# A change to a kernel

A Trainium2 kernel in raw Bass. Each change is traced through the code before it is run; then its result is given, and at the end why.

## The inputs

From the reference program:

~~~python
D_MODEL = 2048
BATCH = 1
SEQ = 256
DEPTH = 1
CHUNK = 64
EPS = 1e-6
S5_GROUPS = 32
S5_GROUP_DIM = 16
S5_WIDTH = S5_GROUPS * S5_GROUP_DIM
S5_STATE = 64
S5_DT_MIN = 1e-3
S5_DT_MAX = 1e-1
HG_HEADS = 6
HG_DK = 128
HG_DV = 128
HG_KEY_WIDTH = HG_HEADS * HG_DK
HG_WIDTH = HG_HEADS * HG_DV
ML_HEADS = 4
ML_DH = 192
ML_WIDTH = ML_HEADS * ML_DH
ML_CONV = 4
MIX_WIDTH = S5_WIDTH + HG_WIDTH + ML_WIDTH
N_BRANCH = 3
FFN_DIM = 5632
FFN_CONV = 3
IN_WIDTHS = (S5_WIDTH,
             HG_KEY_WIDTH, HG_KEY_WIDTH,
             HG_WIDTH, HG_WIDTH,
             ML_WIDTH, ML_WIDTH, ML_WIDTH,
             ML_HEADS, ML_HEADS,
             N_BRANCH * D_MODEL)
IN_TOTAL = 12040
_first_inputs = first_inputs
_narrow_inputs = first_inputs
MLA_HEADS = 8
Q_LORA = 512
KV_LORA = 512
QK_NOPE = 128
QK_ROPE = 64
V_DIM = 128
ROPE_THETA = 10000.0
Q_BLOCK = 128
DIL_HEADS = 8
DIL_DIM = 128
DIL_PATTERNS = ((128, 1), (512, 4), (2048, 16))
DIL_BLOCK = 64
N_BRANCH_2 = 2
def setup_inputs(seed=0):
    out = dict(first_inputs(seed))
    for name, value in second_inputs(seed + 1).items():
        if name != "x":
            out[name + "_2"] = value
    return out
def setup_inputs(seed=0):
    import zlib
    import numpy as np
    out = dict(_drawn_inputs(seed))
    spreads = {}
    factors = {'g_mix_2': 8.0,
     'b_gate_2': 8.0,
     'g_cq_2': 8.0,
     'w_uq_2': 8.0,
     'g_ckv_2': 8.0,
     'w_ukv_2': 6.286,
     'g_q_nope_2': 8.0,
     'g_q_rope_2': 8.0,
     'g_k_nope_2': 8.0,
     'g_k_rope_2': 8.0,
     'g_q_dil_2': 64.0,
     'g_k_dil_2': 64.0,
     'w_o_mla_2': 6.285,
     'g_ffn_2': 29.765}
    for name, (base, spread) in spreads.items():
        noise = np.random.default_rng([zlib.crc32(name.encode()), seed]).standard_normal(out[name].shape)
        drawn = base * np.exp(spread * noise) if base else spread * noise
        out[name] = __import__('jax').numpy.asarray(drawn.astype(out[name].dtype))
    for name, factor in factors.items():
        out[name] = (out[name] * factor).astype(out[name].dtype)
    return out
~~~

## The kernel

This version passes the check below. Parts that the changes do not touch are left out, as marked.

~~~python
from contextlib import ExitStack
import numpy as np
import concourse.bass as bass
from concourse import mybir
F32 = mybir.dt.float32
R32 = mybir.dt.float32r
I32 = mybir.dt.int32
ALU = mybir.AluOpType
ACT = mybir.ActivationFunctionType
AX = mybir.AxisListType
P = 128
T = 256
# ... lines 13 to 25 left out
ML = 4
# ... lines 27 to 33 left out
SPLIT_UP = 34
HEADS = 8
ROW_PICK = 33
# ... lines 37 to 70 left out
    for first, last, at in ((0, 20, 62), (20, 38, 28), (38, 46, 82), (46, 48, 90)):
# ... lines 72 to 78 left out
        self.sem, self.base, self.i, self.per, self.k = sem, 0, None, 0, 0
# ... lines 80 to 99 left out
        before, free = self.consumed[s].value(), self.drained[s].value()
# ... lines 101 to 127 left out
    def skip_tokens(self, groups, first=False):
# ... lines 129 to 133 left out
def build(nc, t, out):
    with ExitStack() as ctx:
        def sb(name, shape, dt=F32):
            return ctx.enter_context(nc.sbuf_tensor(name, shape, dt))
        def alias(name, base, shape, at=0, more=0):
            return nc.alloc_sbuf_tensor_at(name, shape, R32, offset=base + at * T * 4 + more)
# ... lines 140 to 145 left out
        cst = sb("cst", [P, 3, P])
# ... lines 147 to 153 left out
        rows_r = nc.alloc_sbuf_tensor_at("rows_r", [P, T], R32, offset=nc.sbuf_base - S5_STEPS * 2 * S5_STATES * 4)
# ... lines 155 to 159 left out
        ARENA = (nc.sbuf_bytes_remaining - PICKS * 4 - 64) // 4 // 16 * 16
        arena = sb("arena", [P, ARENA])
        arena_base = nc.sbuf_base - ARENA * 4
        pick = sb("pick", [P, PICKS])
        row_sign, row_where = pick[:, 3 * ROW_PICK:3 * ROW_PICK + 1], pick[:, 3 * ROW_PICK + 1:]
        row_sel = ctx.enter_context(nc.sbuf_tensor("row_sel", [P, HEADS], R32))
# ... lines 166 to 168 left out
        w_low = alias("w_low", ring_base, [P, RING, UNIT])
        w_high = alias("w_high", arena_base, [P, RING, UNIT], 94, W_SHIFT)
        mix_high, mix_low = (alias(f"mix_{n}", arena_base, [P, KT, T], a) for n, a in (("high", 46), ("low", 62)))
        in2_early = alias("in2_early", hT_base, [P, 8, 2, T])
        in2_mid = alias("in2_mid", arena_base, [P, 3, 2, T], 88)
        in2_next = alias("in2_next", arena_base, [P, 1, 2, T], 127)
        in2_late = alias("in2_late", arena_base, [P, KT - LATE, 2, T], 0)
# ... lines 176 to 178 left out
        out_both = alias("out_both", arena_base, [P, 2, KT, T], 46)
        out_high, out_low = out_both[:, 0], out_both[:, 1]
        y_high, y_low = alias("y_high", arena_base, [P, 12, T], 4), alias("y_low", arena_base, [P, M_TILES, T], 0)
        u_high = alias("u_high", arena_base, [P, S5_TILES, T], 127)
        h_high, h_low = alias("h_high", arena_base, [P, KT, T], 46), alias("h_low", hT_base, [P, KT, T])
        half_raw = ring[:, 0:2].rearrange("p s (q c) -> p (s q) c", c=HALF)
        half_low = alias("half_low", ring_base, [P, RING, HALF])
        half_high = alias("half_high", ring_base, [P, RING, HALF], 2 * UNIT // T)
        y2_all, y2_band = alias("y2_all", arena_base, [P, HEADS, T], 0), alias("y2_band", arena_base, [P, HEADS, T], 26)
        y2_low = alias("y2_low", arena_base, [P, 26, T], 0)
        up_early, up_late = alias("up_early", hT_base, [P, 8, 2, T]), alias("up_late", arena_base, [P, 8, 2, T], 78)
        ups = [part[:, k] for part in (up_early, up_late) for k in range(8)]
        acts_both = alias("acts_both", arena_base, [P, 2, FF_TILES, T], 0)
# ... lines 192 to 194 left out
        W = 94 * T
        CONV, CA, QH, KH = tiles(78 * T, 6), MT[:, CX0:CX0 + 6], tiles(W + 6 * T, 6), tiles(W + 12 * T, 6)
        rows = arena[0:ML, W + 18 * T:W + 24 * T].rearrange("p (k t) -> p k t", t=T)
# ... lines 198 to 223 left out
        QN, QR, KN = tiles(0, 8), tiles(127 * T, 4), tiles(78 * T, 8)
        VM = arena[:, 86 * T:94 * T].rearrange("p (b h c) -> p b h c", b=TB, c=P)
        SQE, MSE, RSE = tiles(78 * T, 8), tiles(86 * T, 1), tiles(87 * T, 1)
        SQ, MS, RS = tiles(94 * T, 8), tiles(102 * T, 8), tiles(110 * T, 8)
        band = tiles(118 * T, 6)
        CQ, CKV, KR = P2[:, 0:4], P2[:, 4:8], P2[:, 8:10]
        QD, KD = P2[:, 10:18], P2[:, 18:26]
        OA = P2[:, 0:8]
        ES = [SQ[:, 0:2], SQ[:, 2:4]]
        PS = [SQ[:, 4:6], SQ[:, 6:8]]
        BS = [RS[:, 4:6], RS[:, 6:8]]
        bank = [ctx.enter_context(nc.psum_tensor(f"bank{i}", [P, 2, T], F32)) for i in range(4)]
        late = ctx.enter_context(nc.psum_tensor("late", [P, 4, 2, T], F32))
        bank += [late[:, i] for i in range(4)]
        bank_row = [b[:].rearrange("p a t -> p (a t)") for b in bank]
        def sem(name):
            return ctx.enter_context(nc.semaphore(name))
# ... lines 241 to 254 left out
        norm_mean, norm_rooted, norm_done = sem("norm_mean"), sem("norm_rooted"), sem("norm_done")
        norm_rows, norm_spread = sem("norm_rows_ready"), sem("norm_rows_spread")
# ... lines 257 to 289 left out
        raw_squared, raw_summed = sem("raw_squared"), sem("raw_squares_summed")
        acts_rounded, acts_lowered = sem("acts_rounded"), sem("acts_lowered")
        last_acts_lowered = sem("last_acts_lowered")
        down_drained = [sem(f"down_drained{b}") for b in range(2)]
        at_scored, at_max, at_exp, at_p = sem("at_scored"), sem("at_max"), sem("at_exp"), sem("at_p")
# ... lines 295 to 301 stand in the diff
            return vec[0:rows_, c:c + 1]
        def all_tiles(sq, n):
            return [[(ones[:], sq[:, k]) for k in range(n)]]
        def picked(h, part=0):
            c = ROW_PICK * part + 1 - h // 4
# ... lines 307 to 313 stand in the diff
        X_NORM = dict(src=xT, ms=xms, rs=xrs, groups=[None], n=D)
        NORMS = [
            X_NORM,
            dict(src=HH, sq=MSQ, rows=ML, n=ML_DH, groups=[
                [(picked(h, 1 + a // 64 if b - a < P else 0), MSQ[:, k]) for k, a, b, _ in PIECES[h]]
                for h in range(ML)]),
            dict(src=HO, sq=HSQ, rows=HG, groups=each_tile(HSQ, HG), n=P),
            X_NORM,
            X_NORM,
            X_NORM,
            dict(src=CQ, sq=SQE[:, 0:4], ms=MSE, rs=RSE, groups=all_tiles(SQE[:, 0:4], 4), n=512),
# ... lines 325 to 334 stand in the diff
        ]
        N_CQ, N_CKV, N_QD, N_KD, N_KR, N_QR, N_QN, N_KN = range(6, 14)
        SCORES, TURNED, OUTPUT = [2, 3, 0], 6, 7
        def latent_banks(j):
            return 0 if j % 2 == 0 else 2
        @block.sync
        def _(sp):
# ... lines 342 to 345 left out
            def load(src, cols=UNIT):
# ... lines 347 to 349 left out
                sp.dma_start(ring[:, s, 0:cols], src).then_inc(landed[s], 16)
            def stream(src, rounds, cols=UNIT):
                with sp.Fori(0, rounds) as i:
                    units.enter(i, drained=0)
                    for j in range(RING):
                        load(src[i * RING + j], cols)
# ... lines 356 to 366 left out
            sp.dma_start(cst[:], t["cst"]).then_inc(cst_landed, 16)
# ... lines 368 to 374 left out
            def load_half(src, cols=HALF, after=None):
# ... lines 376 to 381 left out
                sp.dma_start(half_raw[:, s, 0:cols], src).then_inc(half_landed[s], 16)
            def load_gate(c):
                m, n = gate_of(c)
                for half in range(2):
                    load_half(t["w_gates"][KT * m + n][:, half * HALF:(half + 1) * HALF])
            for part in range(2):
                for half in range(2):
                    c = slice(half * 4 * ML_DH, (half + 1) * 4 * ML_DH)
# ... lines 390 to 396 left out
            sp.wait_ge(norm_done, 3)
# ... lines 398 to 406 left out
            def load_over(src, after):
# ... lines 408 to 411 left out
                sp.dma_start(ring[:, s], src).then_inc(landed[s], 16)
# ... lines 413 to 428 left out
            sp.dma_start(band, t["band"]).then_inc(band_landed, 16)
# ... lines 430 to 444 left out
        def _(pe):
# ... lines 446 to 450 left out
            def mm(o, lhsT, rhs, first=True, last=True):
                return nc.tensor.matmul(o, lhsT, rhs, start=first, stop=last)
# ... lines 453 to 520 left out
            def tokens(odd, high, low):
# ... lines 522 to 524 left out
                for q, kept in enumerate(units.token_flags(odd)):
                    s, _, _, _, _ = units.next(kept, True)
                    pe.wait_ge(lowered[s], units.lowered[s].value())
                    for b in range(TB):
                        o, tok = bank_row[banks[b]], slice(b * P, (b + 1) * P)
                        for j in range(4):
                            k, c = 4 * q + j, slice(512 * j, 512 * (j + 1))
# ... lines 532 to 556 left out
            def sum_squares():
# ... lines 558 to 561 left out
                if "rows" in n:
                    heads, pieces = len(n["groups"]), len(n["groups"][0])
                    for k in range(pieces):
                        for h in range(heads):
                            one, sq = n["groups"][h][k]
                            q = 32 * (h % 4)
                            last = mm(bank[4][q:q + 32, 0], one, sq, k == 0 and h < 4,
# ... lines 569 to 571 left out
                for g, parts in enumerate(n["groups"]):
                    for k, (one, sq) in enumerate(parts):
                        last = mm(bank[4 + g // 2][:, g % 2], one, sq, k == 0, k == len(parts) - 1)
                last.then_inc(norm_summed, 1)
            casts = [0]
            def spread_rows():
                rows_ = NORMS[norm[0] - 1]["rows"]
                casts[0] += 1
                pe.wait_ge(norm_rows, casts[0])
# ... lines 581 to 586 stand in the diff
            def banks_back():
                pe.wait_ge(norm_mean, norm[0])
            def turn_factor(factor):
                for b in range(TB):
                    c = slice(b * ML, (b + 1) * ML)
                    last = mm(bank[RING + 1][:, 1, c], factor[0:ML, b * P:(b + 1) * P], ident[0:ML, 0:ML])
                last.then_inc(factor_turned, 1)
            def down(m):
                pe.wait_ge(acts_lowered, SPLIT_UP * (m + 1))
                with pe.Fori(0, 8) as i:
# ... lines 597 to 599 left out
                    for b in range(2):
                        pe.wait_ge(down_drained[b], down_free[b].value())
                        down_free[b].add()
                        for q in range(4):
                            s, _, _, _, _ = units.next(False, split=True)
                            pe.wait_ge(lowered[s], units.lowered[s].value())
                            for k in range(DOWN):
# ... lines 607 to 611 left out
                                c = slice(k * P, (k + 1) * P)
# ... lines 613 to 633 left out
            pe.wait_ge(norm_done, 1)
# ... lines 635 to 777 left out
            pe.wait_ge(norm_done, 3)
# ... lines 779 to 836 left out
            banks_back()
# ... lines 838 to 840 left out
            for g in range(GATES2):
                unit_split(project_pairs(in2))
                if g in (4, 10):
                    banks_back()
# ... lines 845 to 852 left out
            def latent(src):
                def body(s, at):
                    for o in range(4):
                        for k in range(4):
                            c = (o * 4 + k) * P
                            last = mm(bank[at + o // 2][:, o % 2], ring[:, s, c:c + P], src[:, k], k == 0, k == 3)
# ... lines 859 to 873 left out
                pe.wait_ge(landed[s], there)
                body(s, at).then_inc(consumed[s], 1)
            pe.wait_ge(norm_done, N_CKV + 1)
            banks_back()
            latent_unit(0, latent(CQ))
# ... lines 879 to 886 stand in the diff
                if i >= 3:
                    pe.wait_ge(at_exp, i - 2)
                if h == HEADS:
                    pe.wait_ge(norm_done, N_KD + 1)
                if h == 0:
                    pe.wait_ge(norm_done, N_KN + 1)
                    pe.wait_ge(key_turned, 1)
# ... lines 894 to 903 stand in the diff
            def output(i):
                h = HEAD_ORDER[i]
                pe.wait_ge(at_pt, i + 1)
                if i:
                    pe.wait_ge(at_kept, i)
# ... lines 909 to 934 left out
            for i in range(2 * HEADS):
# ... lines 936 to 948 left out
                if i == 0:
                    pe.wait_ge(norm_done, N_KN + 1)
                for b in range(TB):
                    for c in range(TB):
                        last = nc.tensor.transpose(bank[TURNED][:, c, b * P:(b + 1) * P],
                                                   ES[i % 2][:, b, c * P:(c + 1) * P], ident)
# ... lines 955 to 972 left out
        def _(act):
# ... lines 974 to 977 left out
            def link(ins):
                ins.then_inc(act_chain, 1)
                chain.add()
                act.wait_ge(act_chain, chain.value())
# ... lines 982 to 998 left out
            def round_weights(cols):
                s, there, _, _, _ = ahead.next(False, split=True)
                act.wait_ge(landed[s], there)
                A(w_high[:, s, 0:cols], ring[:, s, 0:cols], ACT.Copy).then_inc(rounded[s], 1)
# ... lines 1003 to 1008 left out
            def tokens(dst, g, split, factor=None, first=False):
# ... lines 1010 to 1016 left out
                for b in range(TB):
                    A(dst[:, b, 4 * g:4 * g + 4].rearrange("p h c -> p (h c)"), bank_row[banks[b]],
                      ACT.Copy, scale=1.0 if factor is None else factor[:, b, 0:1]).then_inc(drained[banks[b]], 1)
            def round_merged(n, high, whole):
                s, _, _, _, free = units.next()
                act.wait_ge(drained[s], free + 1)
                A(high[:, n], whole[:, n], ACT.Copy).then_inc(merged_rounded, 1)
# ... lines 1024 to 1037 left out
            def round_raw(gain):
                norm[0] += 1
                def high(n):
                    s, _, _, _, free = units.next()
                    act.wait_ge(drained[s], free + 1)
                    A(ups[n][:, 0], xT[:, n], ACT.Copy, scale=v(gain, n)).then_inc(raw_rounded, 1)
# ... lines 1044 to 1051 left out
            def round_down_raw():
                def high(n):
                    A(in2_high[n], xT[:, n], ACT.Copy, scale=s5c[:, 0, n:n + 1]).then_inc(raw_rounded, 1)
# ... lines 1055 to 1073 left out
            def square():
                n = NORMS[norm[0]]
                norm[0] += 1
                act.wait_ge(norm_done, norm[0] - 1)
                A(n["sq"], n["src"], ACT.Square).then_inc(norm_squared, 1)
            def root(at=None):
# ... lines 1080 to 1091 left out
            for g in range(4):
                act.wait_ge(x_landed[g], 16)
                for k in range(4 * g, 4 * g + 4):
                    A(mix_high[:, k], xT[:, k], ACT.Copy, scale=v("mix_norm", k)).then_inc(start_rounded, 1)
# ... lines 1096 to 1154 left out
            def round_gate():
                for half in range(2):
                    s, there, _, _, _ = halves_ahead.next(False, split=True)
                    act.wait_ge(half_landed[s], there)
                    A(half_high[:, s], half_raw[:, s], ACT.Copy).then_inc(half_rounded[s], 1)
            act.wait_ge(cst_landed, 48)
            A(row_sel[:], row_where, ACT.Copy).then_inc(sel_made, 1)
# ... lines 1162 to 1164 left out
            for q in range(RING):
                A(h_high[:, 4 * q:4 * q + 4], hT[:, 4 * q:4 * q + 4], ACT.Copy).then_inc(h_rounded, 1)
            act.wait_ge(rows_abs, 1)
            link(A(rows[:, 0], rows[:, 0], ACT.Exp, scale=-1.0))
            A(rows[:, 0], rows[:, 0], ACT.Ln, bias=1.0).then_inc(rows_log, 1)
            for n, (dst, scale) in enumerate(((QH, 1.0), (KH, ML_DH ** -0.5))):
# ... lines 1171 to 1176 left out
                if n:
                    act.wait_ge(rows_ready, 1)
                    A(rows[:, 5], rows[:, 4], ACT.Exp, scale=-1.0).then_inc(rows_thr, 1)
# ... lines 1180 to 1224 left out
            act.wait_ge(norm_done, 3)
            for m, at in enumerate((Q0, O0)):
                A(y_high[:, 6 * m:6 * m + 6], MT[:, at:at + 6], ACT.Copy).then_inc(y_rounded, 1)
# ... lines 1228 to 1244 left out
            A(u_high[:], MT[:, U0:U0 + S5_TILES], ACT.Copy).then_inc(y_rounded, 1)
# ... lines 1246 to 1248 left out
            def round_act(n):
                A(acts_high[:, bass.ds(n, 1)], ACTS[:, bass.ds(n, 1)], ACT.Copy).then_inc(acts_rounded, 1)
            def copy_half():
# ... lines 1252 to 1255 left out
                A(xms[:], bank[s][:, 1], ACT.Copy).then_inc(half_copied, 1)
            def pair_round(i, cols, late, first=False):
                for j in range(2):
                    round_weights(cols[2 * j])
                    if first and j == 0:
                        root()
                        act.wait_ge(norm_done, norm[0])
# ... lines 1263 to 1283 left out
            def feed_forward():
                half = SPLIT_UP // 2
                pair_round(0, [UNIT] * RING, (False, True), first=True)
                pair_rounds(1, half - 1, (True, True))
                pair_round(half, [UNIT] * RING, (True, False))
                pair_rounds(half + 1, 20 - half, (False, False))
# ... lines 1290 to 1292 left out
                A(acts_high[:, SPLIT_UP:last], ACTS[:, SPLIT_UP:last], ACT.Copy).then_inc(acts_rounded, 1)
                act.wait_ge(ff_done, acts.value())
                A(acts_high[:, last:], ACTS[:, last:], ACT.Copy).then_inc(acts_rounded, 1)
            feed_forward()
            round_down_raw()
            for j in range(2):
# ... lines 1299 to 1302 left out
                root()
            def square_of(at):
                A(NORMS[at]["sq"], NORMS[at]["src"], ACT.Square).then_inc(norm_squared, 1)
                norm[0] += 1
            for u in range(IN2 + GATES2):
# ... lines 1308 to 1310 left out
                if u == 14:
                    act.wait_ge(factor_turned, 2)
                    link(A(acol[:], bank[RING + 1][:, 1, 0:TB * ML].rearrange("p (b h) -> p b h", h=ML), ACT.Copy))
# ... lines 1314 to 1322 left out
                if g in (1, 5, 11, 18, 25):
                    root({1: N_CQ, 5: N_CKV, 11: N_QD, 18: N_KD, 25: N_KR}[g])
                if g == 8:
                    act.wait_ge(norm_done, N_CKV + 1)
# ... lines 1327 to 1337 left out
            def latent_drain(j, dst):
                s, _, _, there, _ = units.next()
                act.wait_ge(consumed[s], there)
                for half in range(2):
                    last = A(dst[half], bank[latent_banks(j) + half][:], ACT.Copy)
                last.then_inc(drained[s], 1)
            def four(x, j):
                return [x[:, 4 * j + 2 * half:4 * j + 2 * half + 2] for half in range(2)]
            def values(j):
                return [VM[:, b, 4 * j:4 * j + 4].rearrange("p (a h) c -> p a (h c)", a=2) for b in range(TB)]
            latent_drain(0, four(QR, 0))
            act.wait_ge(drained[(units.pos - 1) % RING], units.drained[(units.pos - 1) % RING].value())
            square_of(N_QR)
            latent_drain(1, four(QN, 0))
            root(N_QR)
            latent_drain(2, four(QN, 1))
            act.wait_ge(drained[(units.pos - 1) % RING], units.drained[(units.pos - 1) % RING].value())
            act.wait_ge(drained[(units.pos - 2) % RING], units.drained[(units.pos - 2) % RING].value())
            square_of(N_QN)
            latent_drain(3, four(KN, 0))
            root(N_QN)
# ... lines 1359 to 1364 left out
            root(N_KN)
            act.wait_ge(band_landed, 16)
            act.wait_ge(norm_done, N_QR + 1)
            def slope(d):
                A(BS[d % 2], band[:, 0:2], ACT.Copy, scale=SLOPES[d]).then_inc(at_bias, 1)
# ... lines 1370 to 1383 left out
            def keep(i):
# ... lines 1385 to 1387 left out
                A(high[:, h % HEADS], bank[OUTPUT][:, 0], ACT.Copy).then_inc(y2_rounded, 1)
                A(whole[:, h % HEADS], bank[OUTPUT][:, 0], ACT.Copy).then_inc(at_kept, 1)
# ... lines 1390 to 1396 left out
            for i in range(2 * HEADS):
# ... lines 1398 to 1404 left out
                A(PS[i % 2], bank[TURNED][:], ACT.Copy).then_inc(at_pt, 1)
# ... lines 1406 to 1415 left out
        def _(dve):
# ... lines 1417 to 1420 left out
            M, ADD, SUB, MAX, MIN = ALU.mult, ALU.add, ALU.subtract, ALU.max, ALU.min
            def link(ins):
                ins.then_inc(dve_chain, 1)
                chain.add()
                dve.wait_ge(dve_chain, chain.value())
            def stt(o, a, s, b, op0=M, op1=M, **kw):
                return V.scalar_tensor_tensor(out=o, in0=a, scalar=s, in1=b, op0=op0, op1=op1, **kw)
            def tt(o, a, b, op=M):
                return V.tensor_tensor(o, a, b, op)
# ... lines 1430 to 1435 left out
            def reciprocal_root():
# ... lines 1437 to 1441 left out
                ms, rs = (n["ms"][:], n["rs"][:]) if one else (n["ms"], n["rs"])
# ... lines 1443 to 1457 left out
            casts = [0]
            def rows_out():
                rs, tmp = xrs[:], xtmp[:]
# ... lines 1461 to 1466 left out
                stt(rows_r[:], rows_r[:].bitcast(F32), row_sign, xms[:], M, ADD).then_inc(norm_rows, 1)
# ... lines 1468 to 1504 left out
            V.tensor_copy(xtmp[:, 0:1], xrs[:, 0:1]).then_inc(norm_done, 1)
# ... lines 1506 to 1530 left out
            def s5_angles_shifted():
                reduced(r2, kc, float(np.pi / 2)).then_inc(s5_arg, 1)
                c = VAT["hg_lb"]
                tt(lb[:, 0], vec[:, c:c + HG], vec[:, c:c + HG], SUB).then_inc(lb_arg, 1)
# ... lines 1535 to 1600 left out
            for u in range(MIX):
# ... lines 1602 to 1625 left out
                if u >= MIX - KT:
                    k = u - (MIX - KT)
                    stt(hT[:, k], xT[:, k], v("mix_norm", k), xrs[:]).then_inc(h_normed, 1)
# ... lines 1629 to 1632 left out
            def lower_gate():
                for half in range(2):
                    s, _, _, _, _ = half_units.next(False, split=True)
                    dve.wait_ge(half_rounded[s], half_units.rounded[s].value())
                    tt(half_low[:, s], half_raw[:, s], half_high[:, s].bitcast(F32), SUB).then_inc(half_lowered[s], 1)
# ... lines 1638 to 1640 left out
            stt(rows[:, 0], rows[:, 3], -1.0, rows[:, 3], M, MAX).then_inc(rows_abs, 1)
            link(V.tensor_scalar(rows[:, 3], rows[:, 3], 0.0, None, MIN))
            for q in range(RING):
                k = slice(4 * q, 4 * q + 4)
                dve.wait_ge(h_rounded, q + 1)
                tt(h_low[:, k], hT[:, k], h_high[:, k].bitcast(F32), SUB).then_inc(h_lowered, 1)
# ... lines 1647 to 1652 left out
            tt(rows[:, 4], rows[:, 1], rows[:, 3], ADD).then_inc(rows_ready, 1)
# ... lines 1654 to 1657 left out
            for h in range(ML):
                V.tensor_scalar(PM[:, h, 0:T], MB[:, h], acol[:, 0, h:h + 1], 0.0, SUB, MAX)
                V.tensor_scalar(PM[:, h, T:], MB[:, h, P:], acol[:, 1, h:h + 1], 0.0, SUB, MAX).then_inc(ml_arg, 1)
# ... lines 1661 to 1731 left out
            dve.wait_ge(norm_spread, casts[0])
# ... lines 1733 to 1737 left out
            tt(MT[:, O0:O0 + 6], HH, MT[:, O0:O0 + 6]).then_inc(norm_done, 1)
            dve.wait_ge(norm_done, 2)
# ... lines 1740 to 1762 left out
            dve.wait_ge(norm_spread, casts[0])
# ... lines 1764 to 1766 left out
            tt(HQ, HO, MT[:, OG0:OG0 + 6]).then_inc(norm_done, 1)
            dve.wait_ge(norm_done, 3)
# ... lines 1769 to 1780 left out
            def s5_kept(f):
                dve.wait_ge(s5_out, f + 1)
                link(stt(GA[:, f], MT[:, U0 + f], v("s5_d", f), bank[0][:, 0], M, ADD))
                tt(GA[:, f], GA[:, f], bank[0][:, 1], SUB).then_inc(s5_pre, 1)
# ... lines 1785 to 1837 left out
            tt(y_low[:, U0:U0 + S5_TILES], MT[:, U0:U0 + S5_TILES], u_high[:].bitcast(F32), SUB).then_inc(y_lowered, 1)
            merges = [0]
            def merge(pair, third, high, low, split):
# ... lines 1841 to 1844 left out
                def lower_merged(n):
                    dve.wait_ge(merged_rounded, KT * base + n + 1)
                    tt(low[:, n], out_sum[:, n], high[:, n].bitcast(F32), SUB).then_inc(merged_lowered, 1)
                for n in range(KT):
# ... lines 1849 to 1856 left out
                    two = pair(n)
# ... lines 1858 to 1872 left out
            def lower_raw(n, high, low, gain):
                dve.wait_ge(raw_rounded, KT * raws[0] + n + 1)
                stt(low, xT[:, n], gain, high.bitcast(F32), M, SUB).then_inc(raw_lowered, 1)
# ... lines 1876 to 1902 left out
            def raw_root():
                rs = reciprocal_root()
                V.tensor_copy(xtmp[:, 0:1], rs[:, 0:1]).then_inc(norm_done, 1)
                dve.wait_ge(norm_done, norm[0])
# ... lines 1907 to 1959 left out
            c2, c3 = VAT["final_norm"], VAT["g_mix"]
            tt(s5c[:, 0], vec[:, c2:c2 + KT], vec[:, c3:c3 + KT]).then_inc(gains_made, 1)
# ... lines 1962 to 2041 left out
            V.tensor_copy(xtmp[:, 0:1], final_rs[:, 0:1]).then_inc(norm_done, 1)
# ... lines 2043 to 2054 left out
            V.tensor_copy(xtmp[:, 0:1], in2_rs[:, 0:1]).then_inc(norm_done, 1)
# ... lines 2056 to 2059 left out
            dve.wait_ge(norm_done, norm[0])
            dve.wait_ge(in2_made, WHOLE2)
            def mean_step():
                n = NORMS[norm[0]]
                norm[0] += 1
                dve.wait_ge(norm_summed, norm[0])
                if "rows" in n:
                    last = V.tensor_scalar(xms[:], bank[4][:, 0], 1.0 / n["n"], EPS, M, ADD)
                elif len(n["groups"]) == 1:
                    last = V.tensor_scalar(n["ms"][:, 0], bank[4][:, 0], 1.0 / n["n"], EPS, M, ADD)
                else:
                    last = V.tensor_scalar(n["ms"], bank[4][:], 1.0 / n["n"], EPS, M, ADD)
                last.then_inc(norm_mean, 1)
            def root_step():
                n = NORMS[norm[0] - 1]
                dve.wait_ge(norm_rooted, norm[0])
                if "rows" not in n:
                    refine(n["ms"], n["rs"], n["sq"][:, 0:len(n["groups"])])
                    return n["rs"]
                casts[0] += 1
                rows_out()
                dve.wait_ge(norm_rows, casts[0])
            def latent_step(src, gain):
                root = root_step()
                for k in range(4):
                    last = stt(src[:, k], src[:, k], v(gain, k), root[:, 0])
                last.then_inc(norm_done, 1)
                dve.wait_ge(norm_done, norm[0])
            def heads_step(x, gain):
                dve.wait_ge(norm_spread, casts[0])
                for j in range(HEADS // 2):
                    last = stt(x[:, 2 * j:2 * j + 2], x[:, 2 * j:2 * j + 2], v(gain), bank[4 + j][:])
                last.then_inc(norm_done, 1)
                dve.wait_ge(norm_done, norm[0])
            def key_step():
                root = root_step()
                for half in range(2):
                    last = stt(KR[:, half], KR[:, half], v("g_k_rope", half), root[:, 0])
                last.then_inc(norm_done, 1)
                dve.wait_ge(norm_done, norm[0])
# ... lines 2100 to 2107 left out
            for u in range(WHOLE2, IN2):
# ... lines 2109 to 2113 left out
                if 6 <= u < 6 + KT:
                    k = u - 6
                    link(stt(xT[:, k], xT[:, k], v("final_norm", k), final_rs))
            for g in range(GATES2):
# ... lines 2118 to 2122 left out
                if g in (1, 5, 11, 18, 25):
                    mean_step()
# ... lines 2125 to 2128 left out
                if g in (13, 20):
                    root_step()
                if g == 15:
                    heads_step(QD, "g_q_dil")
                if g == 22:
                    heads_step(KD, "g_k_dil")
                if g == 27:
                    key_step()
            lower_ahead(SPLIT2)
# ... lines 2138 to 2164 stand in the diff
            root_step()
            def lower_output(i):
                h = HEAD_ORDER[i]
                dve.wait_ge(y2_rounded, i + 1)
                dve.wait_ge(at_kept, i + 1)
                y, low, high = ((OA[:, h], y2_low[:, 8 + h], y2_all[:, h]) if h < HEADS else
                                (QD[:, h - HEADS], y2_low[:, 10 + h], y2_band[:, h - HEADS]))
                tt(low, y, high.bitcast(F32), SUB).then_inc(y2_lowered, 1)
            def prepare(i):
                h, e, m, s = HEAD_ORDER[i], ES[i % 2], small[:, i % 2], bank[SCORES[i % 3]]
                dve.wait_ge(at_scored, i + 1)
                if h < HEADS:
                    link(V.tensor_reduce(m[:, 0:2], s[:], axis=AX.X, op=MAX))
# ... lines 2178 to 2182 left out
                link(stt(e, s[:], P ** -0.5, BS[h % 2], M, ADD))
                link(V.tensor_reduce(m[:, 0:2], e, axis=AX.X, op=MAX))
                V.tensor_scalar(m[:, 2:4], m[:, 0:2], -1.0, None, M).then_inc(at_max, 1)
            def share(i):
                h, e, m = HEAD_ORDER[i], ES[i % 2], small[:, i % 2]
                dve.wait_ge(at_exp, i + 1)
                if h >= HEADS:
                    for b in range(TB):
                        last = stt(e[:, b], e[:, b], 1.0, band[:, 2 + b], M, M, accum_out=m[:, 4 + b:5 + b])
# ... lines 2192 to 2236 left out
def kernel(**inputs):
# ... lines 2238 to 2247 left out
    return np.ascontiguousarray(y.transpose(2, 1, 0)).reshape(1, T, D)
def unit_tiles(w, group=1):
    K, N = w.shape
    a = w.reshape(K // P, P, N // P, P).transpose(2, 1, 0, 3).reshape(N // P // group, group, P, K)
    return np.ascontiguousarray(a.transpose(0, 2, 1, 3)).reshape(N // P // group, P, group * K)
def token_units(w):
    n = w.shape[1] // 512
    return np.ascontiguousarray(w.reshape(4, 4, P, n, 512).transpose(3, 0, 2, 1, 4)).reshape(4 * n, P, UNIT)
def down_tiles(w):
    a = w.reshape(4, DOWN, P, KT, P).transpose(3, 0, 2, 1, 4)
    return np.ascontiguousarray(a).reshape(4 * KT, P, DOWN * P)
def columns(x):
    return x.reshape(-1, P).T
def host_layout(g):
    a = {}
    w = g["w_in"][0]
    at = np.cumsum([0, 512, 768, 768, 768, 768, 768, 768, 768, 4, 4])
    cut = [w[:, at[n]:at[n + 1]] for n in range(10)]
    a["w_mix"] = unit_tiles(np.concatenate([cut[n] for n in (0, 5, 3, 6, 2, 7, 1, 4)], axis=1))
    a["w_mix"][10:22] = token_units(np.concatenate([cut[3], cut[6]], axis=1))
    a["w_gates"] = unit_tiles(w[:, at[10]:])
    w_if = w[:, at[8]:at[10]].reshape(KT, P, 8).transpose(1, 0, 2)
    a["w_if"] = np.concatenate([w_if[:, :, 0:4], np.zeros((P, KT, 28), np.float32), w_if[:, :, 4:8]], axis=2)
# ... lines 2271 to 2275 left out
    a["w_qk"] = qk.reshape(2, P, 8 * ML_DH)
# ... lines 2277 to 2285 left out
    a["s5_b"] = s5b.reshape(P, 2, 2, 2, P).transpose(0, 2, 1, 3, 4).reshape(P, -1)
    a["s5_b"] = np.ascontiguousarray(a["s5_b"])
    a["s5_c"] = s5c.reshape(P, -1)
    a["w_glu"] = unit_tiles(g["s5_w_glu"][0], 4)
    a["w_branch"] = unit_tiles(g["w_branch"][0])
    a["w_out"] = unit_tiles(g["w_out"][0])
    swap = np.stack([np.arange(FF_TILES), FF_TILES + np.arange(FF_TILES)], axis=1).ravel()
    a["w_up"] = unit_tiles(g["ffn_w_up"][0])[swap]
# ... lines 2294 to 2304 stand in the diff
    a["w_mix2"] = unit_tiles(np.concatenate([g["w_o_mla_2"][0], g["w_o_dil_2"][0]], axis=0))
    a["w_o2"] = unit_tiles(g["w_o_2"][0])
    a["w_up2"] = unit_tiles(g["w_gate_up_2"][0])[swap]
    a["w_down2"] = down_tiles(g["w_down_2"][0])
    vec = np.zeros((P, VCOLS), np.float32)
    def put(name, cols, rows=P):
        vec[0:rows, VAT[name]:VAT[name] + cols.shape[1]] = cols
    put("mix_norm", columns(g["mix_norm"][0]))
    put("final_norm", columns(g["final_norm"]))
    put("ffn_norm", columns(g["ffn_norm"][0]))
    put("g_mix", columns(g["g_mix_2"][0]))
    put("g_ffn", columns(g["g_ffn_2"][0]))
    put("b_gate", columns(g["b_gate_2"][0]))
    taps = np.concatenate([g["ffn_conv_w"][0], g["ffn_conv_b"]], axis=0).reshape(4, 2 * FF_TILES, P)
    put("ffn_conv", taps[:, swap].transpose(2, 1, 0).reshape(P, -1))
    taps = np.concatenate([g["ml_conv_w"][0], g["ml_conv_b"]], axis=0).reshape(5, ML_TILES, P)
    put("ml_conv", taps.transpose(2, 1, 0).reshape(P, -1))
    put("s5_d", columns(g["s5_d"][0]))
    put("b_glu", columns(g["s5_b_glu"][0]))
    put("hg_lb", columns(g["hg_lower_bounds"][0]))
    put("hg_norm", columns(g["hg_norm"][0]))
    put("ml_norm", columns(g["ml_norm"][0]))
    put("g_cq", columns(g["g_cq_2"][0]))
# ... lines 2328 to 2335 stand in the diff
    put("b_ig", g["ml_b_ig"][0].reshape(ML, 1), ML)
    put("b_fg", g["ml_b_fg"][0].reshape(ML, 1), ML)
    a["vec"] = vec
# ... lines 2339 to 2345 stand in the diff
    pick = np.zeros((P, 3, ROW_PICK), np.float32)
    for c in (1, 17):
        pick[:, 0, c] = 1
        pick[:, 1, c] = i < 64
        pick[:, 2, c] = i >= 64
# ... lines 2351 to 2353 left out
    a["pick"] = np.concatenate([pick.reshape(P, -1), sign, where.astype(np.float32)], axis=1)
# ... lines 2355 to 2363 left out
                for win, dil in ((128, 1), (512, 4), (2048, 16)))
    away = np.where(cover > 0, -d, MASKED).astype(np.float32)
    inv = np.float32(10000.0) ** (-np.arange(0, 64, 2, dtype=np.float32) / np.float32(64))
    ang = np.arange(T, dtype=np.float32)[None] * inv[:, None]
    band = np.zeros((P, 6, T), np.float32)
# ... lines 2369 to 2374 stand in the diff
~~~

## The check

Each version is built for the chip and then run in the instruction-level simulator with its race detector on. The run must end, and the outputs must be finite and agree with the reference within bounds. A version can fail by a data race, a semaphore race, a deadlock, NaN or inf, wrong values, a read of memory that it has not written, or a refusal by the build. The simulator fills memory that was never written with NaN and refuses most reads of bytes that still belong to an earlier tile.

## Change 1, to the kernel above

~~~diff
--- before.py
+++ after.py
@@ -295,7 +295,7 @@
         at_turned, at_pt, at_out, at_kept = sem("at_turned"), sem("at_pt"), sem("at_out"), sem("at_kept")
         at_bias = sem("at_bias")
         in2_made, gate2_summed, gate2_done = sem("in2_made"), sem("gate2_summed"), sem("gate2_done")
-        key_turned = sem("key_rope_turned")
+        key_turned, rope_ready, rope_swapped = sem("key_rope_turned"), sem("rope_ready"), sem("rope_swapped")
         block = ctx.enter_context(nc.Block())
         def v(name, n=0, rows_=P):
             c = VAT[name] + n
@@ -307,7 +307,7 @@
             return pick[:, c:c + 32]
         def each_tile(sq, n):
             return [[(picked(k), sq[:, k])] for k in range(n)]
-        blk32, ident, causal = cst[:, 0], cst[:, 1], cst[:, 2]
+        swap32, ident, causal = cst[:, 0], cst[:, 1], cst[:, 2]
         def spread(h, n):
             return ident[0:n, h:h + 1].broadcast_to([n, P])
         squares = [xrs, xtmp]
@@ -325,10 +325,9 @@
             dict(src=CKV, sq=SQE[:, 4:8], ms=MSE, rs=RSE, groups=all_tiles(SQE[:, 4:8], 4), n=512),
             dict(src=QD, sq=SQE, rows=HEADS, groups=each_tile(SQE, HEADS), n=P),
             dict(src=KD, sq=SQE, rows=HEADS, groups=each_tile(SQE, HEADS), n=P),
-            dict(src=KR, sq=SQE[:, 0:2], ms=MSE, rs=RSE, n=64,
-                 groups=[[(blk32, SQE[:, 0]), (blk32, SQE[:, 1])]]),
-            dict(src=QR, sq=RS[:, 4:8], ms=MS[:, 0:2], rs=RS[:, 0:2], n=64,
-                 groups=[[(blk32, RS[:, 4 + g]), (blk32, RS[:, 6 + g])] for g in range(2)]),
+            dict(src=KR[:, 0:1], sq=SQE[:, 0:1], ms=MSE, rs=RSE, groups=all_tiles(SQE[:, 0:1], 1), n=P),
+            dict(src=QR, sq=RS[:, 4:8], rows=HEADS, n=64,
+                 groups=[[(picked(h, 1 + h % 2), RS[:, 4 + h // 2])] for h in range(HEADS)]),
             dict(src=QN, sq=SQ, rows=HEADS, groups=each_tile(SQ, HEADS), n=P),
             dict(src=KN, sq=SQ, rows=HEADS, groups=each_tile(SQ, HEADS), n=P),
             X_NORM,
@@ -581,6 +580,13 @@
                 pe.wait_ge(sel_made, 1)
                 for h in range(rows_):
                     last = mm(bank[4 + h // 2][:, h % 2], row_sel[:, h:h + 1].broadcast_to([P, P]), rows_r[:])
+                last.then_inc(norm_spread, 1)
+            def spread_pairs():
+                casts[0] += 1
+                pe.wait_ge(norm_rows, casts[0])
+                for g in range(HEADS // 2):
+                    two = row_sel[:, 2 * g:2 * g + 2].rearrange("p (h o) -> p h o", o=1).broadcast_to([P, 2, 64])
+                    last = mm(bank[4 + g // 2][:, g % 2], two, rows_r[:])
                 last.then_inc(norm_spread, 1)
             def rows_back():
                 pe.wait_ge(norm_done, norm[0])
@@ -879,8 +885,12 @@
             latent_unit(1, latent(CQ))
             sum_squares()
             latent_unit(2, latent(CQ))
+            spread_pairs()
             latent_unit(3, latent(CKV))
-            banks_back()
+            pe.wait_ge(rope_ready, 1)
+            for g in range(4):
+                last = mm(bank[6 + g // 2][:, g % 2], swap32, QR[:, g])
+            last.then_inc(rope_swapped, 1)
             sum_squares()
             def scores(i):
                 h, at = HEAD_ORDER[i], SCORES[i % 3]
@@ -894,10 +904,8 @@
                 for b in range(TB):
                     c = slice(b * P, (b + 1) * P)
                     if h < HEADS:
-                        r = slice(32 * (h % 4), 32 * (h % 4) + 32)
                         mm(bank[at][:, b], QN[:, h, c], KN[:, h], True, False)
-                        mm(bank[at][:, b], QR[r, h // 4, c], KR[r, 0], False, False)
-                        last = mm(bank[at][:, b], QR[r, 2 + h // 4, c], KR[r, 1], False, True)
+                        last = mm(bank[at][:, b], QR[:, h // 2, c], KR[:, h % 2], False, True)
                     else:
                         last = mm(bank[at][:, b], QD[:, h - HEADS, c], KD[:, h - HEADS])
                 last.then_inc(at_scored, 1)
@@ -2138,27 +2146,28 @@
             units.skip_tokens(2, first=True)
             units.skip(7)
             cos, sin = band[:, 4:5], band[:, 5:6]
-            def rope(x1, x2, n):
-                c, s = cos.broadcast_to([P, n, T]), sin.broadcast_to([P, n, T])
-                a, b, c2 = MS[:, 0:n], MS[:, 2:2 + n], MS[:, 4:4 + n]
-                link(tt(a, x1, c))
-                link(tt(b, x2, s))
-                link(tt(c2, x1, s))
-                link(tt(x1, a, b, SUB))
-                link(tt(b, x2, c))
-                return tt(x2, c2, b, ADD)
             dve.wait_ge(band_landed, 16)
-            rope(KR[:, 0:1], KR[:, 1:2], 1).then_inc(key_turned, 1)
+            tt(KR[:, 0], KR[:, 0], band[:, 4])
+            link(tt(KR[:, 1], KR[:, 1], band[:, 5]))
+            link(tt(KR[:, 0], KR[:, 0], KR[:, 1], ADD))
+            V.tensor_copy(KR[64:, 1], KR[64:, 0])
+            link(V.memset(KR[0:64, 1], 0.0))
+            V.memset(KR[64:, 0], 0.0).then_inc(key_turned, 1)
             dve.wait_ge(key_turned, 1)
             mean_step()
-            root = root_step()
-            for half in range(2):
-                for g in range(2):
-                    k = 2 * half + g
-                    last = stt(QR[:, k], QR[:, k], v("g_q_rope", half), root[:, g])
+            root_step()
+            dve.wait_ge(norm_spread, casts[0])
+            for g in range(2):
+                last = stt(QR[:, 2 * g:2 * g + 2], QR[:, 2 * g:2 * g + 2], v("g_q_rope"), bank[4 + g][:])
+            last.then_inc(rope_ready, 1)
+            dve.wait_ge(rope_ready, 1)
+            tt(MS[:, 0:4], QR, cos.broadcast_to([P, 4, T]))
+            dve.wait_ge(rope_swapped, 1)
+            mean_step()
+            for g in range(2):
+                last = tt(QR[:, 2 * g:2 * g + 2], bank[6 + g][:], sin.broadcast_to([P, 2, T]))
             link(last)
-            rope(QR[:, 0:2], QR[:, 2:4], 2).then_inc(norm_done, 1)
-            mean_step()
+            tt(QR, QR, MS[:, 0:4], ADD).then_inc(norm_done, 1)
             root_step()
             heads_step(QN, "g_q_nope")
             mean_step()
@@ -2294,11 +2303,11 @@
     a["w_down"] = down_tiles(g["ffn_w_down"][0])
     w = g["w_in_2"][0]
     x1, x2 = w[:, 1024:1056], w[:, 1056:1088]
-    a["w_in2"] = unit_tiles(np.concatenate([w[:, 0:1024], x1, x1, x1, x1, x2, x2, x2, x2, w[:, 1088:]], axis=1))
+    a["w_in2"] = unit_tiles(np.concatenate([w[:, 0:1024], x1, x2, x1, x2, x2, x1, x2, x1, w[:, 1088:]], axis=1))
     a["w_in2"][26:34] = token_units(w[:, 3136:4160])
     uq = g["w_uq_2"][0].reshape(512, HEADS, 192)
-    a["w_uq"] = unit_tiles(np.concatenate([uq[:, :, 0:128].reshape(512, -1), uq[:, :, 128:160].reshape(512, -1),
-                                           uq[:, :, 160:192].reshape(512, -1)], axis=1), 4)
+    a["w_uq"] = unit_tiles(np.concatenate([uq[:, :, 0:128].reshape(512, -1), uq[:, :, 128:192].reshape(512, -1)],
+                                          axis=1), 4)
     ukv = g["w_ukv_2"][0].reshape(512, HEADS, 256)
     vals = ukv[:, :, 128:].reshape(4, P, 2, 512).transpose(2, 1, 0, 3).reshape(2, P, UNIT)
     a["w_ukv"] = np.concatenate([unit_tiles(ukv[:, :, 0:128].reshape(512, -1), 4), vals], axis=0)
@@ -2328,8 +2337,9 @@
     put("g_ckv", columns(g["g_ckv_2"][0]))
     for name in ("g_q_nope", "g_k_nope", "g_q_dil", "g_k_dil"):
         put(name, g[name + "_2"][0].reshape(P, 1))
-    for name in ("g_q_rope", "g_k_rope"):
-        put(name, np.tile(g[name + "_2"][0].reshape(2, 32).T, (4, 1)))
+    put("g_q_rope", np.tile(g["g_q_rope_2"][0], 2)[:, None])
+    k_rope = g["g_k_rope_2"][0]
+    put("g_k_rope", np.stack([np.tile(k_rope, 2), np.tile(np.roll(k_rope, 32), 2)], axis=1))
     put("lam_re", columns(g["s5_lam_re"][0].reshape(-1)))
     put("lam_im", columns(g["s5_lam_im"][0].reshape(-1)))
     put("log_dt", columns(np.repeat(g["s5_log_dt"][0], 64)))
@@ -2339,7 +2349,7 @@
     a["xT"] = np.ascontiguousarray(g["x"][0].T.reshape(KT, P, T).transpose(1, 0, 2))
     i = np.arange(P)
     cst = np.zeros((P, 3, P), np.float32)
-    cst[:, 0] = i[:, None] // 32 == i[None] // 32
+    cst[:, 0] = i[:, None] ^ 32 == i[None]
     cst[:, 1] = np.eye(P)
     cst[:, 2] = i[:, None] <= i[None]
     a["cst"] = cst
@@ -2369,6 +2379,6 @@
     band[:, 0:2] = away.reshape(2, P, T).transpose(1, 0, 2)
     band[:, 2:4] = cover.reshape(2, P, T).transpose(1, 0, 2)
     band[:, 4] = np.tile(np.cos(ang), (4, 1))
-    band[:, 5] = np.tile(np.sin(ang), (4, 1))
+    band[:, 5] = np.tile(np.concatenate([-np.sin(ang), np.sin(ang)], axis=0), (2, 1))
     a["band"] = band
     return a
~~~

### Trace

1. Hunks in order.
- Semaphores `rope_ready` and `rope_swapped` are added.
- `cst[:, 0]` is renamed from `blk32` to `swap32`.
- `NORMS`: KR becomes one tile, `all_tiles`, n=P. QR becomes a `rows` norm over 8 heads, n=64, squares in `RS[:, 4:8]`.
- PE: `spread_pairs` is added (banks 4 and 5, `row_sel`, `rows_r`).
- PE: `spread_pairs()` follows unit 2. `banks_back()` after unit 3 becomes a wait on `rope_ready` and four swap matmuls into banks 6 and 7.
- PE `scores`: two rope matmuls of 32 rows become one of 128 rows.
- DVE: `rope` is removed. New key rope in KR, new QR scaling and rope; the QN `mean_step` moves before the QR `norm_done`.
- Host: `w_in2`, `w_uq`, `g_q_rope`, `g_k_rope`, `cst[:, 0]` and `band[:, 5]` are relaid.

2. Key layout. KR tile 0 is x1,x2,x1,x2 and tile 1 is x2,x1,x2,x1, 32 columns each, 256 in all as before, so `w_in2` tile numbers hold. Tile 0 holds the 64 values twice; the sum of its squares over 128 rows divided by 128 is the mean over 64. One group makes `mean_step` take `len(n["groups"]) == 1` and write `n["ms"][:, 0]`, as for CQ. `key_step` multiplies tile `half` by column `half` of `g_k_rope`: column 0 is g1,g2,g1,g2 and column 1, rolled by 32, is g2,g1,g2,g1. These match the tiles.

3. Key rotation. `band[:, 4]` is cos in four blocks; `band[:, 5]` is -sin,+sin,-sin,+sin (64 rows tiled twice gives 128). Row 5: x1·cos + x2·(-sin). Row 37: x2·cos + x1·sin. Both are the rope.

Order: the first product precedes `link(tt(KR[:, 1]...))`, which is the second. Is the unlinked first product complete before the add reads KR 0? The Trainium skill (PSUM page) calls the VectorE queue strict FIFO, and its Vector page says one intervening DVE op removes the stale read. The add is two instructions later and behind a completion wait, so this closes.

4. Key halves. The add is linked. The copy puts rows 64.. of tile 0 in tile 1. `link(V.memset(KR[0:64, 1], 0.0))` touches other rows, and then `V.memset(KR[64:, 0], 0.0)` erases the copy's source. The link stands between copy and erase, with the copy one op ahead of the linked memset. The two inputs of each tensor_tensor start in the same quadrant. `key_turned` comes last, and PE waits on it at h == 0.

5. Query layout. `uq[:, :, 128:192].reshape(512, -1)` gives 512 columns, 64 per head, so QR tile g holds head 2g in rows 0-63 and head 2g+1 in rows 64-127. Column count stays 1536, three groups of four tiles; rope is still the last group.

In `scores`, h=0 uses QR tile 0 and KR 0 (rows 64.. zero); h=5 uses tile 2 and KR 1 (rows 0-63 zero); h=7 uses tile 3 and KR 1. Each contracts only its own 64 rows. Accumulation flags are True/False then False/True, a closed group.

6. QR squares. `picked(h, 1 + h % 2)`: h=0 takes part 1 from column 34, so rows i<64 go to output column 0 and 16. h=5 takes part 2 starting at 66+1-1=66; the set columns 1 and 17 land on outputs 1 and 17 of quadrant 32·(5%4)=32. h=7: part 2, quadrant 96, column 1. Squares are `RS[:, 4 + h // 2]`, 4 to 7. This is the row form that QD uses, with start only for h<4 per quadrant. `mean_step` divides by 64, right for one head.

7. Spread. `two` is `[P, 2, 64]` with steps 1 and 0: columns 0-63 select head 2g and 64-127 head 2g+1, 128 stationary columns in all. Output for g=0..3 is bank 4 halves 0,1 and bank 5 halves 0,1. DVE reads `bank[4 + g]` for QR tiles 2g and 2g+1; they agree. Is a stationary operand with two free dims legal? The skill's SBUF page says later dims are step/count pairs along the partition, and partitions still come from dim 0. The builder's own treatment of this shape is not shown. `row_sel` and `rows_r` are R32, as in `spread_rows`; `sel_made` was waited on the same queue by earlier spreads.

8. Counts. PE `casts` rises in `spread_pairs`; DVE `casts` rises in `root_step`, which now takes the rows branch for QR. Both add one, so later `norm_rows` and `norm_spread` waits stay aligned. `rows_r` is rewritten for QN only after DVE waited `norm_spread` for QR.

9. Progress. ACT: drain 0, square QR, drain 1, `root(N_QR)`, drain 2, square QN, drain 3, `root(N_QN)`. PE: units 0,1, QR sums, unit 2, spread. Unit 2 uses banks 0/1, freed by drain 0. The spread needs `norm_rows`, which needs `root(N_QR)`, which needs only the QR mean. PE then does unit 3 (banks 2/3, after drain 1), waits `rope_ready`, swaps and sums QN. DVE waits `rope_swapped`, then `norm_summed`, both from PE without any QR `norm_done` in the printed lines. No cycle appears. The bodies of `root` and the start of `sum_squares` are left out; printed `square_of` waits on no `norm_done`.

10. Does the removed `banks_back()` leave bank 4 open? PE now passes `rope_ready`, which follows both the QR mean and the two `stt` reads of banks 4 and 5. That is stronger. Spread into banks 4 and 5 waits `norm_rows`, after the mean read.

11. Swap. Python binds `^` before `==`, so `cst[:, 0]` has a one where column = row ^ 32, a symmetric permutation. Bank 6/7 half g%2 receives QR tile g with 32-blocks exchanged: row 5 gets x2, times -sin; row 37 gets x1, times +sin. The gain was applied before. Each matmul is its own start/stop group in one half bank, so clearing bits loses nothing.

12. Hazards on QR and MS. `rope_ready` covers both gain writes before PE reads. `tt(MS[:, 0:4], QR, cos...)` reads QR before it is overwritten; overwriting follows `rope_swapped`. The MS product precedes the mean and two more ops, then `link(last)`, before the final add. Each DVE instruction has one PSUM input. DVE reads banks 6/7 only after `mean_step()`, so after PE has summed QN in bank 4. Could the QN spread reach 6/7 early? It waits a `norm_rows` produced by `root_step()` after the last add. TURNED (bank 6) waits `norm_done` at N_KN + 1.

13. `xms` is rewritten by the moved QN mean. Earlier readers are ACT `root(N_QR)`, closed by `norm_rooted`, and DVE's own `rows_out`. ACT's BS writes into `RS[:, 4:6]` wait `norm_done` N_QR + 1, after PE's QR sums.

14. No fault was found. The riskiest new access is the overwriting of QR and the reading of bank 6/7 beside PE, closed by `dve.wait_ge(rope_swapped, 1)`; the remaining doubt is the builder's view of the two-dim stationary operand and the omitted `root`. The forecast is a pass.

Verdict before the run: it passes the check (chance of passing: 83 in 100).

### Result

The version was refused by the build.

~~~text
AssertionError: matmul: the stationary operand (lhsT) lowers to [[8, 128], [1, 2], [0, 64]], which must be a [K, M] pattern with exactly one free dimension (got 3 dims including the partition dim); slice or rearrange lhsT so its free dims merge (the compiler back end: "RHS AP can only have one free dimension")
  line 443, in build: @block.tensor
  line 888, in _: spread_pairs()
  line 589, in spread_pairs: last = mm(bank[4 + g // 2][:, g % 2], two, rows_r[:])
  line 451, in mm: return nc.tensor.matmul(o, lhsT, rhs, start=first, stop=last)
~~~

## Trying a fix

Step 7 of the trace raised this doubt without settling it: `two` in `spread_pairs` lowers to [[8, 128], [1, 2], [0, 64]]. The build allows one free dimension, but steps 1 and 0 cannot merge. A repair must lay the 128 columns out contiguously; `MS[:, 0:2]` has exactly 8 times 64 columns.

~~~diff
--- before.py
+++ after.py
@@ -586,6 +586,6 @@
                 pe.wait_ge(norm_rows, casts[0])
                 for g in range(HEADS // 2):
-                    two = row_sel[:, 2 * g:2 * g + 2].rearrange("p (h o) -> p h o", o=1).broadcast_to([P, 2, 64])
-                    last = mm(bank[4 + g // 2][:, g % 2], two, rows_r[:])
+                    two = MS[:, g // 2, (g % 2) * P:(g % 2 + 1) * P]
+                    last = mm(bank[4 + g // 2][:, g % 2], two, rows_r[:].bitcast(F32))
                 last.then_inc(norm_spread, 1)
             def rows_back():
@@ -2156,4 +2156,6 @@
             dve.wait_ge(key_turned, 1)
             mean_step()
+            link(V.tensor_copy(MS[:, 0:2].rearrange("p a (h c) -> p (a h) c", c=64),
+                               row_where.rearrange("p (h o) -> p h o", o=1).broadcast_to([P, HEADS, 64])))
             root_step()
             dve.wait_ge(norm_spread, casts[0])
~~~

Each stationary slice is now 128 adjacent F32 columns, one free dimension. The linked copy completes before `rows_out` raises `norm_rows`, on which PE waits, and the cos product overwrites `MS` only after `norm_spread`. Both operands are F32, so no rounding rule applies. The old QR mean wrote the same two tiles at this point, so no space is added. The remaining risk lies in later faults that the refusal hid, such as the QR row norm in `root`, whose body is left out. Chance of passing: 80 in 100.

The patched version failed with a data race.

~~~text
RaceCondition: Single-core race (core 0)
WRITE(arena) without proper synchronization with prior op READ(arena) which is DVE instruction #1916, but this WRITE is only synchronized with DVE instructions through #1915.
Prior Instruction I-14570 : DVE TensorTensor wait:S[rope_ready]>=1 out=[dt.float32@arena_set+26112:[[33616, 128], [1, 1024]]] in=[dt.float32@arena_set+32512:[[33616, 128], [1, 1024]], dt.float32@arena_set+31232:[[33616, 128], [0, 4], [1, 256]]] op=AluOpType.mult 
Current Instruction I-14574 : DVE TensorTensor out=[dt.float32@arena_set+32512:[[33616, 128], [1, 512]]] in=[dt.float32@late_set+1024:[[2048, 128], [1, 512]], dt.float32@arena_set+31488:[[33616, 128], [0, 2], [1, 256]]] op=AluOpType.mult 
~~~

### A second try, on top of the first

The build refusal that the first try addressed is gone, and a race that it hid now shows. The prior DVE op #1916 is `tt(MS[:, 0:4], QR, cos.broadcast_to([P, 4, T]))`: it waits `rope_ready` and reads the 1024 QR columns at 32512. The current op is the first `tt(QR[:, 2 * g:2 * g + 2], bank[6 + g][:], ...)`, writing 512 columns at 32512. The race comes from change 1: DVE has waited only through #1915, the gain write before `rope_ready`. `rope_swapped` proves that PE finished its reads, not that the product did; `mean_step` waits on PE's sums and only raises `norm_mean`. Trace step 12 closed the product's write but not its read of QR. A repair must wait for the product's completion before QR is overwritten. Linking the product does that. The key products and copy already have a link before their overwrites.

~~~diff
--- before.py
+++ after.py
@@ -2164,5 +2164,5 @@
             last.then_inc(rope_ready, 1)
             dve.wait_ge(rope_ready, 1)
-            tt(MS[:, 0:4], QR, cos.broadcast_to([P, 4, T]))
+            link(tt(MS[:, 0:4], QR, cos.broadcast_to([P, 4, T])))
             dve.wait_ge(rope_swapped, 1)
             mean_step()
~~~

The link raises `dve_chain` on the product and waits for it, so both overwrites of QR follow its read, and the final add also finds `MS` written. The chain counter is kept by `link` itself, so no other count moves, and DVE waits on nothing but its own earlier op. The selector built by the first try raised no complaint up to this point. What remains is a later race or wrong value that the run had not reached. Chance of passing: 85 in 100.

The patched version passed the check.

The run confirms both patches together: the contiguous selector in `MS[:, 0:2]` and the linked product pass the check, though not run on a chip. They cure both faults. The spread gives up its R32 operands. The first try's "must lay the 128 columns out contiguously" is too strong: `[P, 64]` broadcasts of single columns also have one free dimension, but were not tried.

## Why change 1 failed

The deciding rule comes from the message: the stationary operand must be `[K, M]` with exactly one free dimension. Here the two free dimensions would merge only if the outer step equalled the inner step times the inner count: 0 × 64 = 0, against an outer step of 1. Before the change, `spread_rows` broadcast a single column, `row_sel[:, h:h + 1]`, which leaves one free dimension.

The second rule, for these two instructions, is that the later VectorE write over `QR` needs the completion of the earlier op that reads it, as the race report demands even within one engine. A semaphore raised before the earlier op says nothing of it, even when the signal returns through another engine. The removed `rope` put a `link` on every product before it overwrote `x1` or `x2`.

On a chip. The build refuses this version, so no program exists and nothing reaches a chip.

The trace in hindsight. Step 7 went wrong. It asked "Is a stationary operand with two free dims legal?" at the exact line, answered with the SBUF page's general operand layout, and left "The builder's own treatment of this shape is not shown." It had already written the steps 1 and 0, but did not test whether the two dimensions merge. The printed stationary operands around it, such as `ring[:, s, c:c + P]` and `row_sel[:, h:h + 1].broadcast_to([P, P])`, keep one free dimension; this was the new form. Step 14 named the doubt yet forecast a pass.

Steps 12 and 14 also leaned on `rope_swapped` for the overwriting of QR. Step 12 found a completion wait for the product's result in `MS`. For its reading of QR it only said that the product "reads QR before it is overwritten", and named no wait that covers that read. The refusal hid this second fault until the first try built; the patched version links the product.

To carry over. When a change gives matmul a new stationary view, write out its step/count pairs after slicing and broadcasting, and check that the free dimensions merge into one; several columns each repeated do not. When a semaphore is meant to guard an overwrite, check that the waits before the overwrite cover the completion of every earlier read, the writing engine's own reads included.
